# A change to a kernel

A Trainium2 kernel in raw Bass. Each change is traced through the code before it is run; then its result is given, and at the end why.

## The inputs

From the reference program:

~~~python
D_MODEL = 2048
BATCH = 1
SEQ = 256
DEPTH = 2
DEC_BATCH = 8
DEC_SEQ = 4
PAST_LEN = 2048
PAGE_SIZE = 128
N_MIXERS = 2
N_HG = (DEPTH + 1) // 2
N_GLA = DEPTH // 2
HG_KEY = 128
HG_HEADS = D_MODEL // HG_KEY
HG_VAL = D_MODEL // HG_HEADS
HG_DIM = HG_HEADS * HG_KEY
GLA_HEADS = 4
GLA_KEY_DIM = D_MODEL // 2
GLA_VAL_DIM = D_MODEL
GLA_KEY = GLA_KEY_DIM // GLA_HEADS
GLA_VAL = GLA_VAL_DIM // GLA_HEADS
GLA_RANK = 16
GLA_GATE_NORM = 16.0
GLA_IN = 2 * GLA_KEY_DIM + 2 * GLA_VAL_DIM + GLA_RANK
D_FF = 4 * D_MODEL
CHUNK = 64
ALPHA = (2.0 * DEPTH) ** 0.25
BETA = (8.0 * DEPTH) ** -0.25
EPS = 1e-5
kernel_name = "hgrn2_gla_adaln_deepnorm_step"
_drawn_inputs = setup_inputs
def setup_inputs(seed: int = 0) -> dict:
    key = jax.random.key(seed)
    ks = jax.random.split(key, 32)
    nrm = lambda k, shape, s: jax.random.normal(k, shape, jnp.float32) * s
    d_sc = D_MODEL ** -0.5
    hg_w_in = jnp.concatenate([
        nrm(ks[0], (N_HG, D_MODEL, HG_DIM), d_sc),
        nrm(ks[1], (N_HG, D_MODEL, HG_DIM), d_sc),
        nrm(ks[2], (N_HG, D_MODEL, HG_DIM), d_sc * BETA),
        nrm(ks[3], (N_HG, D_MODEL, HG_DIM), d_sc)], -1)
    gla_w_in = jnp.concatenate([
        nrm(ks[4], (N_GLA, D_MODEL, GLA_KEY_DIM), d_sc),
        nrm(ks[5], (N_GLA, D_MODEL, GLA_KEY_DIM), d_sc),
        nrm(ks[6], (N_GLA, D_MODEL, GLA_VAL_DIM), d_sc * BETA),
        nrm(ks[7], (N_GLA, D_MODEL, GLA_VAL_DIM), d_sc),
        nrm(ks[8], (N_GLA, D_MODEL, GLA_RANK), d_sc)], -1)
    return {
        "x_prompt": nrm(ks[9], (BATCH, SEQ, D_MODEL), 1.0),
        "x_sample": nrm(ks[10], (DEC_BATCH, DEC_SEQ, D_MODEL), 1.0),
        "state_hgrn": nrm(ks[11], (N_HG, DEC_BATCH, HG_HEADS, HG_KEY, HG_VAL), 0.5),
        "state_gla": nrm(ks[12], (N_GLA, DEC_BATCH, GLA_HEADS, GLA_KEY, GLA_VAL), 0.5),
        "c_prompt": nrm(ks[13], (BATCH, D_MODEL), 1.0),
        "c_sample": nrm(ks[14], (DEC_BATCH, D_MODEL), 1.0),
        "w_ada": nrm(ks[15], (DEPTH, D_MODEL, 6 * D_MODEL), d_sc * 0.5),
        "b_ada": nrm(ks[16], (DEPTH, 6 * D_MODEL), 0.02),
        "ln_w": 1.0 + nrm(ks[17], (DEPTH, 2, D_MODEL), 0.02),
        "ln_b": nrm(ks[18], (DEPTH, 2, D_MODEL), 0.02),
        "hg_w_in": hg_w_in,
        "hg_lb_raw": nrm(ks[19], (N_HG, HG_DIM), 0.5),
        "hg_norm_w": 1.0 + nrm(ks[20], (N_HG, HG_DIM), 0.02),
        "hg_w_out": nrm(ks[21], (N_HG, HG_DIM, D_MODEL), HG_DIM ** -0.5 * BETA),
        "gla_w_in": gla_w_in,
        "gla_w_gk2": nrm(ks[22], (N_GLA, GLA_RANK, GLA_KEY_DIM), GLA_RANK ** -0.5),
        "gla_b_gk": nrm(ks[23], (N_GLA, GLA_KEY_DIM), 0.1),
        "gla_norm_w": 1.0 + nrm(ks[24], (N_GLA, GLA_VAL_DIM), 0.02),
        "gla_w_out": nrm(ks[25], (N_GLA, GLA_VAL_DIM, D_MODEL), GLA_VAL_DIM ** -0.5 * BETA),
        "w_up": nrm(ks[26], (DEPTH, D_MODEL, D_FF), d_sc),
        "w_down": nrm(ks[27], (DEPTH, D_FF, D_MODEL), D_FF ** -0.5 * BETA),
    }
def setup_inputs(seed=0):
    import zlib
    import numpy as np
    out = dict(_drawn_inputs(seed))
    spreads = {}
    factors = {'hg_norm_w': 8.0, 'gla_norm_w': 8.0}
    for name, (base, spread) in spreads.items():
        noise = np.random.default_rng([zlib.crc32(name.encode()), seed]).standard_normal(out[name].shape)
        drawn = base * np.exp(spread * noise) if base else spread * noise
        out[name] = __import__('jax').numpy.asarray(drawn.astype(out[name].dtype))
    for name, factor in factors.items():
        out[name] = (out[name] * factor).astype(out[name].dtype)
    return out
~~~

## The kernel

This version passes the check below. Parts that the changes do not touch are left out, as marked.

~~~python
import numpy as np
import concourse.bass as bass
from concourse import mybir
F32 = mybir.dt.float32
F32R = mybir.dt.float32r
U8 = mybir.dt.uint8
ALU = mybir.AluOpType
ACT = mybir.ActivationFunctionType
P = 128
D = 2048
KB = D // P
TP, NB, TB = 256, 8, 4
TS = NB * TB
T = TP + TS
NSEQ = 1 + NB
DEPTH = 2
# ... lines 17 to 28 left out
class Stage:
    def __init__(self, before, iters, steps, ada=None, emptied_by="", lead=0, opening=None):
        self.before, self.iters, self.steps, self.lead = before, iters, steps, lead
# ... lines 32 to 59 left out
    def ada_tile(self, n, i):
        return self.a0 + self.lead + n * self.n_ada + i
    def first_ada(self, s):
        return sum(count for t, count in self.ada.items() if t < s)
    def emptied(self, n, p):
        e = self.emptied_by[p]
        return e, self.emptied0[e] + n * self.emptied_by.count(e) + self.emptied_by[:p + 1].count(e)
# ... lines 67 to 71 left out
        st, p = self, p - 2
# ... lines 73 to 92 left out
    def evicted(self, n, at):
        st, at = self, at - RING
        while at < 0:
            if isinstance(n, int) and n == 0:
                st = st.before
                if st is None:
# ... lines 99 to 101 left out
                n = n - 1
            at += len(st.items(n))
        kind, i = st.items(n)[at]
        if kind == "w":
# ... lines 106 to 114 stand in the diff
LOW = Stage(MLP0, 1, 4, {0: KB}, emptied_by="A")
GLA = Stage(LOW, GLA_HEADS, 24, emptied_by="AAAAVV")
GLO = Stage(GLA, 1, 32, emptied_by="V" * 8)
MLP1 = Stage(GLO, 4, 64, emptied_by="A" * 8 + "V" * 8)
# ... lines 119 to 146 left out
def build_program(nc, A):
# ... lines 148 to 151 left out
    a_hi = mem.put("a_hi", [P, KB, T], F32R)
    a_lo = mem.put("a_lo", [P, KB, T], F32R)
# ... lines 154 to 158 left out
    masks = mem.put("masks", [P, 8, P], U8)
    bmask = mem.put("bmask", [P, NB])
    b_ada_at = mem.at
    b_ada = mem.put("b_ada_t", [P, DEPTH, 6 * KB])
    lnv = mem.put("lnv", [P, 2, DEPTH, 2, KB])
    vec = mem.put("vec", [P, 56])
# ... lines 165 to 181 left out
    boot = mem.scratch([(act0, act1), (act1, end)], [
# ... lines 183 to 190 left out
    hg = mem.scratch([(half, act1), (act1, end)], common("hg") + [
        ("hg.v", [P, 2, T]), ("hg.g", [P, 2, T]), ("hg.att", [P, 2, 3, P]), ("hg.atts", [64, 2, TS]),
        ("hg.tm", [P, 2, 4, P]), ("hg.ts", [96, 4, P], F32R), ("hg.vsm", [96, 2, NB, P], F32R), ("hg.sq", [P, T]),
        ("hg.s0", [P, 2, NB, P]), ("hg.sp", [P, 2, P]), ("hg.ada", [P, 256])])
# ... lines 195 to 204 left out
    main = nc.alloc_psum_tensor("main", [P, 4, 512], F32)
    b4, b5, b6, b7 = (nc.alloc_psum_tensor(f"bank{i}", [P, 512], F32) for i in (4, 5, 6, 7))
    sems = {}
    def S(name):
        if name not in sems:
            sems[name] = nc.alloc_semaphore(name)
        return sems[name]
    raw_loaded = [S(f"raw_loaded{i}") for i in range(RING)]
    hi_ready = S("hi_ready")
    lo_ready = S("lo_ready")
    tile_done = S("tile_done")
    ada_used = S("ada_used")
    panel_read = {"A": S("panel_read_act"), "V": S("panel_read_dve")}
    act_step, dve_step, pool_step = S("act_step"), S("dve_step"), S("pool_step")
    ada_copied = S("ada_copied")
# ... lines 220 to 228 stand in the diff
    a_high = S("a_high")
    a_ready = S("a_ready")
    act_high, act_ready = S("act_high"), S("act_ready")
    z_done = S("z_done")
    z_ready = S("z_ready")
    ln_sum, ln_mean, ln_centered = S("ln_sum"), S("ln_mean"), S("ln_centered")
    ln_parts, ln_parts_out = S("ln_parts"), S("ln_parts_out")
    ln_squared, ln_var, ln_rstd, ln_scaled = S("ln_squared"), S("ln_var"), S("ln_rstd"), S("ln_scaled")
    y_turned, y_read, y_stored = S("y_turned"), S("y_read"), S("y_stored")
    y_ready = S("y_ready")
    h_terms = S("h_terms")
# ... lines 240 to 249 left out
    H, G = mixer("hg", 2, 2), mixer("gl", 4, 2)
# ... lines 251 to 269 left out
    def level_mask(L, n):
        return masks[:, L, :].unsqueeze(1).to_broadcast([P, n, P])
    def seqs(v):
        return v.rearrange("p k (b t) -> p k b t", t=TB)
    def per_token(v):
        return v.unsqueeze(3).to_broadcast([P, v.shape[1], NB, TB])
    def per_seq(v):
# ... lines 277 to 282 stand in the diff
    gl_state_out = A["new_gla_sample"][0].rearrange("b h (j k) v -> h b k j v", j=2)
    def in_register(engine, *values):
        for value in values:
            if not isinstance(value, int):
# ... lines 287 to 299 left out
    def _(sp):
        for dst, src in ((ident[:, :], A["const_ident"]), (boot["c"][0:1, :], A["c_prompt"]),
                         (boot["c"][1:NSEQ, :], A["c_sample"])):
            sp.dma_start(dst, src).then_inc(c_loaded, 16)
        for dst, src in ((boot["x"][:, 0, :], A["x_prompt"][0, 0:P, :]), (boot["x"][:, 1, :], A["x_prompt"][0, P:TP, :]),
                         (boot["x"][0:TS, 2, :], A["x_sample"].rearrange("b t d -> (b t) d"))):
            sp.dma_start(dst, src).then_inc(x_loaded, 16)
        def load(st, n, source):
            for at, (kind, i) in enumerate(st.items(n)):
                slot, _ = st.ring(n, kind, i)
                before = st.evicted(n, at)
                if before:
                    in_register(sp, before[1] + 1)
                    if not isinstance(n, int):
                        sp.wait_ge(c_loaded, 16)
                    sp.wait_ge(lo_ready if before[0] == "w" else ada_used, before[1] + 1)
# ... lines 316 to 322 stand in the diff
            for n in range(written_out):
                load(st, n, source)
            if st.iters > written_out:
                with sp.Fori(written_out, st.iters) as n:
                    load(st, n, source)
        def ada_tile(layer, kb, col):
            return w_ada[layer, kb * P:(kb + 1) * P, cols(col, ADA_W)]
# ... lines 330 to 335 stand in the diff
            p, t = HG_FIRST[i] if isinstance(n, int) and n == 0 else divmod(i, 4)
            return weights(hg_in, t * 512, n * 256 + (D, 0, 2 * D, 3 * D)[p])
        def mlp_tile(layer):
            def source(n, kind, i):
                if kind == "lead":
                    return ada_tile(1, i, 2 * ADA_W)
                if kind == "a":
                    return ada_tile(1, i // 2, n * 2 * ADA_W + (3 + i % 2) * ADA_W)
                if i < 32:
                    return weights(w_up[layer], i % 4 * 512, n * D + i // 4 * 256)
# ... lines 346 to 354 left out
        run(HG, hg_tile, written_out=2)
# ... lines 356 to 366 left out
    def _(pe):
        mm, turn = nc.tensor.matmul, nc.tensor.transpose
        def gemm(st, n, g, p, t, x_hi, x_lo, blocks=(0, 1), between=None, banks=None):
            if t == 0 and not banks:
                free = st.bank_free(n, p)
                if free:
                    pe.wait_ge(panel_read[free[0]], free[1])
            pe.wait_ge(lo_ready, st.tile(n, g) + 1)
            slot = st.split_slot(g)
            for k in range(4):
                kb = 4 * t + k
                if k == 2 and between:
                    between()
                for j in blocks:
                    out = banks[j][:, 0:T] if banks else main[:, st.bank(p) + j, 0:T]
                    hi, lo = (w[:, slot, k, j * P:(j + 1) * P] for w in (w_hi, w_lo))
                    mm(out, hi, x_hi[:, kb, :], start=kb == 0, stop=False)
                    mm(out, hi, x_lo[:, kb, :], start=False, stop=False)
                    last = mm(out, lo, x_hi[:, kb, :], start=False, stop=kb == KB - 1)
            last.then_inc(tile_done, 1)
        def ada(st, n, i, kb, bank, col, first, kind="a"):
            slot, count = st.ring(n, kind, i)
            pe.wait_ge(raw_loaded[slot], 16 * count)
# ... lines 390 to 393 left out
        def ada_turn(count, places, src):
            pe.wait_ge(ada_copied, count)
# ... lines 396 to 398 left out
        pe.wait_ge(c_loaded, 16 * 3)
        groups = 0
        def turn_samples(bank, at, src, copies=3):
# ... lines 402 to 409 left out
        def turn_group(parts):
            nonlocal groups
            if groups >= 4:
                pe.wait_ge(boot_read, groups - 3)
            for at, src, r in parts:
                last = turn(main[:, groups % 4, at:at + r], src, ident[0:r, 0:r])
            last.then_inc(boot_turned, 1)
# ... lines 417 to 430 stand in the diff
            if q >= 2 and first == 0:
                pe.wait_ge(ada_copied, q - 1)
            for kb in range(first, last):
                ada(HG, 0, KB * q + kb, kb, b6, 256 * (q % 2), kb == 0, kind="lead")
        def quarter_turn(q):
            if q >= 2:
# ... lines 437 to 477 stand in the diff
            x = hg["x"][:, L % 2]
            lhs, rhs = (hg["k"], hg["q"]) if L == 0 else (x, x)
            bank = b4 if L % 2 == 0 else b5
            if L == 0:
                pe.wait_ge(panel_read["V"], HG.emptied(n, 1)[1])
# ... lines 483 to 486 left out
                else:
                    pe.wait_ge(panel_read["A"], HG.emptied(n, 2)[1])
# ... lines 489 to 507 left out
        def hg_turn(pn, h):
            if h == 0:
                pe.wait_ge(H["kd_ready"], pn + 1)
                pe.wait_ge(panel_read["A"], HG.emptied(pn, 2)[1])
# ... lines 512 to 514 left out
            for j, (src, t) in enumerate([("v", 0), ("v", 1), ("k", 0), ("k", 1)]):
                src = hg["v"] if src == "v" else hg["x"][:, 1]
                last = turn(b6[:, j * P:(j + 1) * P], src[:, h, t * P:(t + 1) * P], ident[:, :])
            last.then_inc(H["turned"], 1)
        def hg_sample_turn(pn):
            pe.wait_ge(mod_ready, 5 + pn)
            for j, (src, h) in enumerate([("v", 0), ("v", 1), ("k", 0), ("k", 1)]):
                src = hg["v"] if src == "v" else hg["x"][:, 1]
# ... lines 523 to 569 left out
        def hg_step(n, s, own, prev):
# ... lines 571 to 594 left out
            if own:
                if s in HG.ada:
                    first = HG.first_ada(s)
# ... lines 598 to 610 left out
        def out_projection(st, tail, event, after=None):
# ... lines 612 to 620 left out
        def hgo_ada(s):
            if s in HGO.ada:
                first = HGO.first_ada(s)
# ... lines 624 to 630 left out
            elif s == 28:
                pe.wait_ge(mod_ready, ADA_HGO)
                ada_turn(ADA_HGO + 1, [b7[:, 0:P], b7[:, P:2 * P]], hg["ada"])
        def layer_norm(i, event, filler=None):
# ... lines 635 to 637 left out
            mm(b4[:, 0:T], ones[:, :], mu[:, :], start=True, stop=True).then_inc(ln_mean, 1)
# ... lines 639 to 647 left out
            mm(b4[:, 0:T], ones[:, :], rstd[:, :], start=True, stop=True).then_inc(ln_var, 1)
# ... lines 649 to 653 left out
        def ln1_ada(first, last):
            if first == 0:
                pe.wait_ge(mod_ready, ADA_MLP0 + MLP0.iters - 1)
            for i in range(first, last):
                ada(LOW, 0, i, i, b6, 0, i == 0)
        def mlp(st, event, with_ada):
            for n in range(st.iters):
                for s in range(64):
# ... lines 662 to 668 left out
                    if with_ada and s in st.ada:
                        if s == 0 and n > 0:
                            pe.wait_ge(mod_ready, ADA_MLP0 - 1 + n)
                        first = st.first_ada(s)
                        for i in range(first, first + st.ada[s]):
                            kb, c = divmod(i, 2)
# ... lines 675 to 682 left out
        pe.wait_ge(mod_ready, ADA_LN0 - 1)
# ... lines 684 to 687 left out
        def gl_level(n, L, prev):
# ... lines 689 to 691 left out
            if L == 0:
                pe.wait_ge(panel_read["A"], GLA.emptied(n, 1)[1])
# ... lines 694 to 710 left out
        def gl_gate(n, j, prev):
            if j == 0:
                if prev:
                    pe.wait_ge(G["ps_read"], 2 * n)
                else:
                    pe.wait_ge(panel_read["A"], LOW.emptied(0, 0)[1])
# ... lines 717 to 721 left out
        def gl_turn_v(n, t):
            if t == 0:
                pe.wait_ge(panel_read["A"], GLA.emptied(n, 3)[1])
                pe.wait_ge(G["level_read"], 9 * n + 3)
                pe.wait_ge(mod_ready, ADA_LOW)
# ... lines 727 to 868 left out
    def _(act):
        tally = Tally(act, act_step)
        step = tally.step
        F = nc.scalar.activation
        def cast(st, n, g):
            slot, count = st.ring(n, "w", g)
            act.wait_ge(raw_loaded[slot], 16 * count)
            if not isinstance(n, int) or st.tile(n, g) >= SPLIT:
                act.wait_ge(tile_done, st.tile(n, g) - (SPLIT - 1))
            F(w_hi[:, st.split_slot(g)].rearrange("p k n -> p (k n)"), raw[:, slot, :], ACT.Copy).then_inc(hi_ready, 1)
        def panel_done(st, n, g):
            act.wait_ge(tile_done, st.tile(n, g) + 1)
        def h_chunk(e, first, c):
            if c >= 2:
                act.wait_ge(a_ready, 4 * e + c - 1)
            for i in range(4):
                kb = 4 * c + i
# ... lines 886 to 888 left out
            act.wait_ge(a_float, 4 * first + c + 1)
            act.wait_ge(a_sample, 4 * first + c + 1)
            F(a_hi[:, 4 * c:4 * c + 4, :], ln["h"][:, c % 2], ACT.Copy).then_inc(a_high, 1)
        def split_h(e, first, src_base, after_first=None):
            for c in range(4):
# ... lines 894 to 896 left out
                h_chunk(e, first, c)
        def split_o(c):
            F(a_hi[:, 4 * c:4 * c + 4, :], o_buf[:, 4 * c:4 * c + 4, :], ACT.Copy).then_inc(a_high, 1)
        rows = boot["rows"]
        boots = [
            (rows[0:96, 0, :], A["b_ada"][0].rearrange("(r c) -> r c", c=P)),
            (rows[0:96, 1, :], A["b_ada"][1].rearrange("(r c) -> r c", c=P)),
            (rows[0:64, 2, :], A["ln_w"].rearrange("l i (r c) -> (l i r) c", c=P)),
            (rows[64:128, 2, :], A["ln_b"].rearrange("l i (r c) -> (l i r) c", c=P)),
            (rows[0:16, 3, :], A["hg_lb_raw"][0].rearrange("(r c) -> r c", c=P)),
# ... lines 907 to 918 stand in the diff
        act.wait_ge(lb_ready, 1)
        F(lbv[:, 0, :], lbv[:, 0, :], ACT.Exp).then_inc(lb_exp, 1)
# ... lines 921 to 938 stand in the diff
            F(x, x, ACT.Ln, bias=ones[:, 0:1]).then_inc(M["silu_soft"], 1)
        def silu_exp(M, count, x):
            act.wait_ge(M["silu_lin"], count)
            F(x, x, ACT.Exp).then_inc(M["silu_exp"], 1)
# ... lines 943 to 963 left out
        def head_rstd(M, wait, src, width):
            act.wait_ge(M["summed"], wait)
            step(F(rstd[:, :], src[:, 0:T], ACT.Ln, scale=1.0 / width, bias=eps[:, :]))
# ... lines 967 to 971 left out
                          ).then_inc(H["s0_loaded"][h], 16)
        def hg_ada_copy(used, count, bank=b5):
            act.wait_ge(ada_used, used)
# ... lines 975 to 983 stand in the diff
            act.wait_ge(H["gate_lin"], n + 1)
            for h in range(2):
                last = F(hg["k"][:, h], hg["x"][:, 0, h], ACT.Exp, bias=lbv[:, 1, cols(2 * n + h, 1)])
            last.then_inc(H["k_ready"], 1)
        def hg_bounded_gate(n):
            act.wait_ge(H["gate_mix"], n + 1)
            step(F(hg["suf"][:, :, :], hg["suf"][:, :, :], ACT.Exp))
            F(hg["suf"][:, :, :], hg["suf"][:, :, :], ACT.Ln, bias=ones[:, 0:1]).then_inc(H["gate_soft"], 1)
        def hg_step(n, s, own, prev):
            pn = n - 1
            if prev:
# ... lines 995 to 1002 left out
                elif s in (3, 4):
                    h = s - 3
                    act.wait_ge(H["turned"], 2 * pn + h + 1)
                    F(hg["tm"][:, h].rearrange("p a c -> p (a c)"), b6[:, :], ACT.Copy).then_inc(H["turned_read"], 1)
                    if h == 0:
                        act.wait_ge(H["s_turned"], pn + 1)
                        F(hg["ts"].rearrange("p a c -> p (a c)"), b7[0:96, :], ACT.Copy).then_inc(H["s_turned_read"], 1)
                elif s in (5, 7):
# ... lines 1011 to 1015 left out
                    F(hg["sq"][:, :], b7[:, 0:T], ACT.Square).then_inc(H["o_read"], 1)
# ... lines 1017 to 1021 left out
                if s == 7:
                    act.wait_ge(H["ps_done"], pn + 1)
                    F(hg["sp"].rearrange("p h v -> p (h v)"), b4[:, 0:256], ACT.Copy).then_inc(H["ps_read"], 1)
# ... lines 1025 to 1035 left out
                    for h in range(2):
                        act.wait_ge(H["s_stored"][h], 16 * (pn + 1))
                        hg_load(n, h)
            if own:
# ... lines 1040 to 1046 stand in the diff
                elif s == 8:
                    hg_ada_copy(HG.ada_tile(n, KB), ADA_HG + n)
                    panel_done(HG, n, 7)
                    silu_soft(H, hg["q"][:, :, :], panel(HG, 1))
                elif s == 9:
                    silu_exp(H, 2 * n + 1, hg["q"][:, :, :])
                elif s == 12:
                    panel_done(HG, n, 11)
                    F(hg["v"][:, :, :], panel(HG, 2), ACT.Copy).then_inc(panel_read["A"], 1)
                if s >= 10:
                    level_exp(H, hg, n, s - 9)
        def hg_iteration(n):
            for s in range(16):
                cast(HG, n, s + AHEAD)
                hg_step(n, s, True, True)
            panel_done(HG, n, 15)
            act.wait_ge(H["o_ready"], 2 * n)
# ... lines 1064 to 1074 stand in the diff
            panel_done(HG, 0, HG_FIRST.index((2, 3)))
            F(hg["v"][:, 0, :], b4[:, 0:T], ACT.Copy)
            F(hg["v"][:, 1, :], b5[:, 0:T], ACT.Copy).then_inc(panel_read["A"], 1)
# ... lines 1078 to 1087 stand in the diff
        hg_opening()
        tally.start("hg_act")
        with act.Fori(1, HG_PAIRS) as n:
            tally.at(n, 1)
            hg_iteration(n)
        tally.end(HG_PAIRS - 1)
        def out_projection(st, tail):
# ... lines 1095 to 1097 left out
            for s in range(32):
# ... lines 1099 to 1101 left out
                if s == 5:
                    (act.wait_ge(H["o_ready"], 16) if st is HGO else act.wait_ge(G["o_ready"], GLA_HEADS))
# ... lines 1104 to 1106 left out
        def out_first(st):
            act.wait_ge(*((H["o_ready"], 14) if st is HGO else (G["o_ready"], GLA_HEADS - 1)))
        out_first(HGO)
        out_projection(HGO, lambda s: hg_step(HG_PAIRS, s, False, True))
        def filler_copy(used, count):
            act.wait_ge(ada_used, used)
            act.wait_ge(ada_turned, count - 1)
            F(mlp_b["ada"][:, 0:256], b6[:, 0:256], ACT.Copy).then_inc(ada_copied, 1)
        def layer_norm(i, e, after_first=None):
# ... lines 1116 to 1120 left out
            F(rstd[:, :], b5[:, 0:T], ACT.Copy).then_inc(ln_parts_out, 1)
# ... lines 1122 to 1126 left out
        def mlp(st, e, n, with_ada, last_n=False):
            for s in range(64):
                if not (last_n and s + AHEAD >= 64):
                    cast(st, n, s + AHEAD)
                if s % 4 == 0 and 4 <= s <= 32:
# ... lines 1132 to 1136 left out
                    F(r, panel(st, p), ACT.Relu).then_inc(panel_read["A"], 1)
                    act.wait_ge(panel_read["A"], st.emptied(n, p)[1])
                    F(act_hi[:, 2 * p:2 * p + 2, :], r, ACT.Square).then_inc(act_high, 1)
                if with_ada and s == 49:
                    act.wait_ge(ada_used, st.ada_tile(n, st.n_ada))
                    act.wait_ge(ada_turned, ADA_MLP0 - 1 + n)
                    F(mlp_b["ada"][:, :], b4[:, :], ACT.Copy).then_inc(ada_copied, 1)
# ... lines 1144 to 1154 left out
        def gl_state_copy(n, j):
            act.wait_ge(G["ps_done"], 2 * n + j + 1)
            F(gl["sp"][:, :], b6[:, :], ACT.Copy).then_inc(G["ps_read"], 1)
# ... lines 1158 to 1160 left out
        def gl_step(n, s, own, prev):
            pn = n - 1
            if prev:
# ... lines 1164 to 1172 left out
                if s == 5:
                    act.wait_ge(G["or_done"], pn + 1)
                    F(gl_os, b7[:, :], ACT.Copy).then_inc(G["or_read"], 1)
# ... lines 1176 to 1179 left out
                for v, at in enumerate((6, 7, 8, 9)):
                    if s == at:
                        act.wait_ge(G["o_done"], 4 * pn + v + 1)
                        F(o_buf[:, cols(4 * pn + v, 1), 0:TP].rearrange("p a t -> p (a t)"), (b7, b6)[v % 2][:, 0:TP],
                          ACT.Copy).then_inc(G["o_read"], 1)
# ... lines 1185 to 1190 left out
            if own:
# ... lines 1192 to 1201 left out
                if s == 5:
# ... lines 1203 to 1205 left out
                    F(gl["q"][:, :, :], panel(GLA, 0), ACT.Copy, scale=GLA_K ** -0.5).then_inc(panel_read["A"], 1)
                elif s == 8:
                    panel_done(GLA, n, 7)
                    F(gl["k"][:, :, :], panel(GLA, 1), ACT.Copy).then_inc(panel_read["A"], 1)
                elif s in (12, 16):
                    j = (s - 12) // 4
                    panel_done(GLA, n, s - 1)
                    F(gl["v"][:, 2 * j:2 * j + 2, :], panel(GLA, 2 + j), ACT.Copy).then_inc(panel_read["A"], 1)
# ... lines 1214 to 1220 left out
                if s == 18:
                    for t in range(2):
                        act.wait_ge(G["turned"], 3 * n + t + 1)
                        F(gl["vt"][:, t, :], (b6, b7)[t][:, :], ACT.Copy).then_inc(G["turned_read"], 1)
                elif s == 19:
                    key_exp(G, gl, n)
                elif s == 20:
                    act.wait_ge(G["s_turned"], 2 * n + 1)
                    F(gl["vs"][:, :], b6[0:96, :], ACT.Copy).then_inc(G["s_turned_read"], 1)
                elif s == 21:
                    act.wait_ge(G["turned"], 3 * n + 3)
                    F(gl["kt"].rearrange("p t j c -> p (t j c)"), b5[:, :], ACT.Copy).then_inc(G["turned_read"], 1)
                    act.wait_ge(G["s_turned"], 2 * n + 2)
                    F(gl["ks"].rearrange("p j c -> p (j c)"), b7[0:96, 0:256], ACT.Copy).then_inc(G["s_turned_read"], 1)
# ... lines 1235 to 1250 left out
        F(gl["low"][:, :], main[:, LOW.bank(0) + 1, 0:T], ACT.Copy).then_inc(panel_read["A"], 1)
# ... lines 1252 to 1277 left out
    def _(dve):
        tally = Tally(dve, dve_step)
        step = tally.step
        V = nc.vector
        def split(st, n, g):
            slot, _ = st.ring(n, "w", g)
            dve.wait_ge(hi_ready, st.tile(n, g) + 1)
            s = st.split_slot(g)
            V.tensor_tensor(w_lo[:, s].rearrange("p k n -> p (k n)"), raw[:, slot, :],
                            w_hi[:, s].rearrange("p k n -> p (k n)").bitcast(F32), ALU.subtract).then_inc(lo_ready, 1)
# ... lines 1288 to 1291 left out
        def sample_h(c):
# ... lines 1293 to 1295 left out
            V.tensor_tensor(h, h, per_token(c0[:, k, 1:NSEQ]), ALU.add).then_inc(a_sample, 1)
        def mod_update(layer, block0, groups, count, src):
            dve.wait_ge(ada_turned, count)
            for i in range(groups):
                out = mod[:, layer, cols(block0 + 8 * i, 8), :].rearrange("p (j s) q -> p s j q", s=2)
                bias = b_ada[:, layer, cols(block0 + 8 * i, 8)].rearrange("p (j s) -> p s j", s=2)
                for s_ in range(2):
                    ps = src[i][:, s_ * P:(s_ + 1) * P].rearrange("p (j q) -> p j q", q=32)[:, :, 0:NSEQ]
                    last = V.tensor_tensor(out[:, s_], ps, bias[:, s_].unsqueeze(2).to_broadcast([P, 4, NSEQ]), ALU.add)
            last.then_inc(mod_ready, 1)
        V.memset(c_t[:, :, :], 0.0).then_inc(c_set, 1)
        dve.wait_ge(boot_turned, 1)
        V.tensor_copy(boot["c_f"].rearrange("p k q -> p (k q)"), main[:, 0, 0:KB * NSEQ]).then_inc(boot_read, 1)
        dve.wait_ge(c_exp, 1)
        ce = boot["c_e"][:, :, :]
        step(V.tensor_scalar(ce, ce, 1.0, None, ALU.add))
# ... lines 1312 to 1336 stand in the diff
        step(V.reciprocal(lbv[:, 1, :], lbv[:, 0, :]))
        step(V.tensor_tensor(lbv[:, 0, :], lbv[:, 0, :], lbv[:, 1, :], ALU.mult))
        step(V.tensor_tensor(lbv[:, 1, :], lbv[:, 0, :], lbv[:, 0, :], ALU.subtract))
        step(V.tensor_scalar(lbv[:, 0, :], lbv[:, 1, :], 0.0, 1.0 - 1e-6, ALU.max, ALU.min))
        V.tensor_scalar(lbv[:, 3, :], lbv[:, 0, :], LB_LEAST, None, ALU.max).then_inc(lb_ready, 1)
        dve.wait_ge(lb_logs, 1)
        step(V.tensor_scalar(lbv[:, 3, :], lbv[:, 0, :], LB_LEAST, -1e30, ALU.is_lt, ALU.mult))
        step(V.tensor_tensor(lbv[:, 2, :], lbv[:, 2, :], lbv[:, 3, :], ALU.add))
        def quarter_update(q):
            dve.wait_ge(ada_turned, q + 1)
            k = slice(4 * q, 4 * q + 4)
            out = mod[:, 0, 0:2 * KB, :].rearrange("p (m k) c -> p m k c", m=2)[:, :, k, :].rearrange(
                "p m (j s) c -> p s m j c", s=2)
            bias = b_ada[:, 0, 0:2 * KB].rearrange("p (m k) -> p m k", m=2)[:, :, k].rearrange(
                "p m (j s) -> p s m j", s=2)
            for s_ in range(2):
                at = 256 * (q % 2) + P * s_
# ... lines 1354 to 1373 stand in the diff
        def silu_lin(M, count, x, src):
            dve.wait_ge(M["silu_soft"], count)
            V.scalar_tensor_tensor(out=x, in0=src, scalar=0.0, in1=x, op0=ALU.min, op1=ALU.subtract
                                   ).then_inc(M["silu_lin"], 1)
        def silu_mul(M, count, x, src, st, n, p):
            dve.wait_ge(M["silu_exp"], count)
            V.tensor_tensor(x, x, src, ALU.mult).then_inc(panel_read["V"], 1)
            dve.wait_ge(panel_read["V"], st.emptied(n, p)[1])
# ... lines 1382 to 1410 left out
        def sample_split(M, count, parts):
            dve.wait_ge(M["s_turned_read"], count)
# ... lines 1413 to 1430 left out
        def hg_gate(n):
            t1, t2, pre, suf = hg["x"][:, 0], hg["x"][:, 1], hg["pre"], hg["suf"]
            dve.wait_ge(H["gate_log"], n + 1)
            step(V.scalar_tensor_tensor(out=pre[:, :, :], in0=t1, scalar=0.0, in1=t2, op0=ALU.min,
                                        op1=ALU.subtract))
            V.tensor_tensor(t1, pre[:, :, :], t1, ALU.subtract).then_inc(H["gate_lin"], 1)
            for h in range(2):
                last = V.tensor_scalar(t2[:, h], pre[:, h], lbv[:, 1, cols(2 * n + h, 1)], None, ALU.add)
            step(last)
            for h in range(2):
                last = V.tensor_scalar(pre[:, h], t2[:, h], lbv[:, 2, cols(2 * n + h, 1)], None, ALU.max)
            step(last)
            for h in range(2):
                last = V.scalar_tensor_tensor(out=suf[:, h], in0=t2[:, h], scalar=lbv[:, 2, cols(2 * n + h, 1)],
                                              in1=pre[:, h], op0=ALU.min, op1=ALU.subtract)
            last.then_inc(H["gate_mix"], 1)
# ... lines 1447 to 1450 left out
        def hg_step(n, s, own, prev):
# ... lines 1452 to 1489 left out
            if own:
# ... lines 1491 to 1501 left out
                if s == 13:
                    mod_update(0, 8 * n + 2 * KB, 1, ADA_HG + n, [b7])
        def hg_iteration(n):
            for s in range(16):
                split(HG, n, s + AHEAD)
                hg_step(n, s, True, True)
            silu_lin(H, 2 * n + 2, hg["g"][:, :, :], panel(HG, 3))
        def hg_opening():
# ... lines 1510 to 1525 stand in the diff
        tally.start("hg_dve")
        with dve.Fori(1, HG_PAIRS) as n:
            tally.at(n, 1)
            hg_iteration(n)
        tally.end(HG_PAIRS - 1)
        def residual(st, n, p, layer, gate, j):
            src = panel(st, p)
            for i in range(2):
                kb = 2 * j + i
                V.scalar_tensor_tensor(out=z[:, kb, 0:TP], in0=src[:, i, 0:TP], scalar=mod[:, layer, gate * KB + kb, 0:1],
                                       in1=z[:, kb, 0:TP], op0=ALU.mult, op1=ALU.add)
            k = slice(gate * KB + 2 * j, gate * KB + 2 * j + 2)
            V.tensor_tensor(seqs(zs[:, :, :]), seqs(src[:, :, TP:T]), per_token(mod[:, layer, k, 1:NSEQ]), ALU.mult
                            ).then_inc(panel_read["V"], 1)
            dve.wait_ge(panel_read["V"], st.emptied(n, p)[1])
            zk = z[:, 2 * j:2 * j + 2, TP:T]
            V.tensor_tensor(zk, zk, zs[:, :, :], ALU.add).then_inc(z_done, 1)
# ... lines 1543 to 1565 left out
        def layer_norm(i, e):
            layer, which = divmod(i, 2)
# ... lines 1568 to 1601 left out
        def mlp(st, e, n, layer, with_ada, last_n=False):
            for s in range(64):
# ... lines 1604 to 1612 left out
                if s % 4 == 0 and s > 32:
                    if s == 36:
                        dve.wait_ge(z_ready, 1 if st is MLP0 else 3)
# ... lines 1616 to 1743 left out
        for g in range(12):
# ... lines 1745 to 1747 left out
            V.tensor_copy(yout[0:r, i, c * 512:(c + 1) * 512], main[0:r, g % 4, :]).then_inc(y_read, 1)
    @block.gpsimd
    def _(pool):
        nc.gpsimd.memset(ones[:, :], 1.0)
        nc.gpsimd.memset(eps[:, :], EPS).then_inc(boot_set, 1)
        def sums(M, buf, n, steps_before):
            for L in range(1, 9):
# ... lines 1755 to 1757 left out
                nc.gpsimd.tensor_tensor(suf1, suf1, last_of(pre2), ALU.add).then_inc(pool_step, 1)
                pool.wait_ge(pool_step, steps_before + 8 * n + L)
                nc.gpsimd.tensor_tensor(pre2, pre2, last_of(pre1), ALU.add).then_inc(M["sums_ready"], 1)
        pool_steps = 0
        def step(instruction):
            nonlocal pool_steps
            pool_steps += 1
            instruction.then_inc(pool_step, 1)
            pool.wait_ge(pool_step, pool_steps)
        def feature_sum(i, before):
            for j in range(8):
                pool.wait_ge(z_done, before + j + 1)
                for kb in (2 * j, 2 * j + 1):
                    if kb == 0:
                        continue
                    first = z[:, 0, :] if kb == 1 else mu[:, :]
                    add = nc.gpsimd.tensor_tensor(mu[:, :], first, z[:, kb, :], ALU.add)
                    if kb < KB - 1:
                        step(add)
            add.then_inc(ln_sum, 1)
# ... lines 1778 to 1794 left out
            sums(G, gl, n, before_gla)
        pool_steps += 8 * GLA_HEADS
        feature_sum(2, z_before[GLO])
        affine(2)
# ... lines 1799 to 1805 stand in the diff
    def step(self, instruction):
        self.count += 1
        instruction.then_inc(self.sem, 1)
        self.engine.wait_ge(self.sem, self.count + self.turn)
    def start(self, name):
        self.name, self.before = name, self.count
    def at(self, n, first):
        self.turn = n * STEPS[self.name] - first * STEPS[self.name]
    def end(self, iterations):
        assert self.count - self.before == STEPS[self.name], (self.name, self.count - self.before)
        self.count, self.turn = self.before + iterations * STEPS[self.name], 0
# ... lines 1817 to 1822 left out
def shape_constants():
    s, t = np.arange(P)[:, None], np.arange(P)[None, :]
    masks = np.zeros((P, 8, P), np.float32)
    masks[:, 0] = s == t
    for L in range(1, 8):
        m = 1 << (L - 1)
        masks[:, L] = (s // (2 * m) == t // (2 * m)) & (s // m % 2 == 0) & (t // m % 2 == 1)
    bmask = (np.arange(P)[:, None] % TS // TB == np.arange(NB)[None, :]).astype(np.float32)
# ... lines 1831 to 1845 left out
~~~

## The check

Each version is built for the chip and then run in the instruction-level simulator with its race detector on. The run must end, and the outputs must be finite and agree with the reference within bounds. A version can fail by a data race, a semaphore race, a deadlock, NaN or inf, wrong values, a read of memory that it has not written, or a refusal by the build. The simulator fills memory that was never written with NaN and refuses most reads of bytes that still belong to an earlier tile.

## Change 1, to the kernel above

~~~diff
--- before.py
+++ after.py
@@ -106,9 +106,12 @@
             return kind, st.tile(n, i)
         return kind, st.a0 + i if kind == "lead" else st.ada_tile(n, i)
 HG_FIRST = [(p, t) for t in range(4) for p in range(3)] + [(3, t) for t in range(4)]
-HG_OPENING = [item for q in range(4) for item in (
-    [("lead", KB * q + i) for i in range(KB)] + [("w", 3 * q + i) for i in range(3)])] + [
-    ("w", g) for g in range(12, 16)] + [("a", i) for i in range(KB)]
+def lead_tiles(chunk, first=0, last=KB):
+    return [("lead", KB * chunk + i) for i in range(first, last)]
+def first_weights(first, last):
+    return [("w", g) for g in range(first, last)]
+HG_OPENING = (lead_tiles(0) + lead_tiles(1) + first_weights(0, 4) + lead_tiles(2, 0, 8) + first_weights(4, 6) +
+              lead_tiles(2, 8) + first_weights(6, 9) + lead_tiles(3) + first_weights(9, 16) + [("a", i) for i in range(KB)])
 HG = Stage(None, HG_PAIRS, 16, {3: 3, 4: 3, 5: 3, 6: 3, 7: 4}, "AVAV", lead=4 * KB, opening=HG_OPENING)
 HGO = Stage(HG, 1, 32, {1: 4, 2: 4, 3: 4, 4: 4, 9: 4, 14: 4, 19: 4, 24: 4}, emptied_by="V" * 8)
 MLP0 = Stage(HGO, 4, 64, {s: 4 for s in range(0, 48, 6)}, "A" * 8 + "V" * 8, lead=KB)
@@ -220,9 +223,9 @@
     ada_turned = S("ada_turned")
     mod_ready = S("mod_ready")
     boot_loaded, boot_set = S("boot_loaded"), S("boot_set")
-    c_loaded, x_loaded = S("c_loaded"), S("x_loaded")
+    c_loaded, x_loaded, masks_loaded = S("c_loaded"), S("x_loaded"), S("masks_loaded")
     boot_turned, boot_read = S("boot_turned"), S("boot_read")
-    c_set = S("c_set")
+    c_set, masks_set = S("c_set"), S("masks_set")
     c_exp, c_ready, lb_exp, lb_ready, lb_logs = S("c_exp"), S("c_ready"), S("lb_exp"), S("lb_ready"), S("lb_logs")
     a_float = S("a_float")
     a_sample = S("a_sample")
@@ -277,6 +280,8 @@
         return v.unsqueeze(2).to_broadcast([P, v.shape[1], NSEQ])
     def panel(st, p, n=2):
         return main[:, st.bank(p):st.bank(p) + n, 0:T]
+    def first_panel(p):
+        return main[:, 2 - 2 * p:4 - 2 * p, 0:T]
     hg_state = A["state_hgrn"][0].rearrange("b h k v -> h k b v")
     hg_state_out = A["new_hgrn_sample"][0].rearrange("b h k v -> h k b v")
     gl_state = A["state_gla"][0].rearrange("b h (j k) v -> h b k j v", j=2)
@@ -316,7 +321,7 @@
                 dst = raw[:, slot, :]
                 if kind == "w":
                     dst = dst.rearrange("p (k n) -> p k n", k=4)
-                elif kind == "lead" and st is HG:
+                elif kind == "lead" and st is HG and i >= 2 * KB:
                     dst = dst.rearrange("p (m x) -> p m x", m=2)
                 sp.dma_start(dst, source(n, kind, i)).then_inc(raw_loaded[slot], 16)
         def run(st, source, written_out=1):
@@ -330,6 +335,8 @@
         def hg_tile(n, kind, i):
             if kind == "lead":
                 q, kb = divmod(i, KB)
+                if q < 2:
+                    return ada_tile(0, kb, q * D)
                 return w_ada[0, kb * P:(kb + 1) * P, 0:2 * D].rearrange("p (m x) -> p m x", m=2)[:, :, cols(512 * q, 512)]
             if kind == "a":
                 return ada_tile(0, i, n * ADA_W + 2 * D)
@@ -417,14 +424,14 @@
             groups += 1
         rows = boot["rows"]
         turn_group([(NSEQ * kb, boot["c"][0:NSEQ, kb * P:(kb + 1) * P], NSEQ) for kb in range(KB)])
-        pe.wait_ge(boot_loaded, 16 * BOOT_LOADS)
-        turn_group([(0, rows[0:96, 0, :], 96), (96, rows[0:96, 1, :], 96)])
-        turn_group([(0, rows[:, 2, :], P), (P, rows[0:56, 3, :], 56)])
         pe.wait_ge(x_loaded, 16 * 3)
         for i in range(3):
             r = P if i < 2 else TS
             for c in range(4):
                 turn_group([(r * j, boot["x"][0:r, i, (4 * c + j) * P:(4 * c + j + 1) * P], r) for j in range(4)])
+        pe.wait_ge(boot_loaded, 16 * BOOT_LOADS)
+        turn_group([(0, rows[0:96, 0, :], 96), (96, rows[0:96, 1, :], 96)])
+        turn_group([(0, rows[:, 2, :], P), (P, rows[0:56, 3, :], 56)])
         pe.wait_ge(c_ready, 1)
         pe.wait_ge(boot_set, 1)
         def quarter_ada(q, first, last):
@@ -437,41 +444,52 @@
                 pe.wait_ge(mod_ready, q - 1)
             at = 256 * (q % 2)
             ada_turn(q + 1, [b7[:, at:at + P], b7[:, at + P:at + 2 * P]], boot["ada"])
+        first_banks = [(main[:, 2], main[:, 3]), (main[:, 0], main[:, 1]), (b4, b5), (main[:, 2], main[:, 3])]
         def first_gemm(g, between=None):
             p, t = HG_FIRST[g]
             if g == 0:
                 pe.wait_ge(boot_read, 15)
             if p == 0:
                 pe.wait_ge(a_ready, t + 1)
-            gemm(HG, 0, g, p, t, a_hi, a_lo, banks=(b4, b5) if p == 2 else None, between=between)
+            if g == HG_FIRST.index((3, 0)):
+                pe.wait_ge(panel_read["A"], HG.emptied(0, 0)[1])
+            gemm(HG, 0, g, p, t, a_hi, a_lo, banks=first_banks[p], between=between)
         def hg_opening():
-            quarter_ada(0, 0, KB)
-            quarter_turn(0)
-            for q in range(1, 4):
-                quarter_ada(q, 0, 6)
-                first_gemm(3 * q - 3)
-                quarter_ada(q, 6, 9)
-                first_gemm(3 * q - 2)
-                quarter_ada(q, 9, 12)
-                first_gemm(3 * q - 1)
-                quarter_ada(q, 12, KB)
+            for q in range(2):
+                quarter_ada(q, 0, KB)
                 quarter_turn(q)
+            first_gemm(0)
+            quarter_ada(2, 0, 4)
+            first_gemm(1)
+            quarter_ada(2, 4, 8)
+            first_gemm(2)
+            quarter_ada(2, 8, 10)
+            first_gemm(3)
+            quarter_ada(2, 10, 13)
+            first_gemm(4)
+            quarter_ada(2, 13, KB)
+            quarter_turn(2)
+            first_gemm(5)
+            quarter_ada(3, 0, 7)
+            first_gemm(6)
+            quarter_ada(3, 7, KB)
+            quarter_turn(3)
+            first_gemm(7)
+            first_gemm(8)
             def own_ada(first, last):
                 for i in range(first, last):
                     ada(HG, 0, i, i, b7, 256, i == 0)
             for g in range(9, 14):
                 first_gemm(g)
+            own_ada(0, 7)
             hg_level(0, 0, False)
-            own_ada(0, 3)
             first_gemm(14)
+            own_ada(7, 11)
             hg_level(0, 1, False)
-            own_ada(3, 6)
             first_gemm(15, lambda: hg_level(0, 2, False))
-            own_ada(6, 9)
+            own_ada(11, KB)
             hg_level(0, 3, False)
-            own_ada(9, 12)
             hg_level(0, 4, False)
-            own_ada(12, KB)
             hg_level(0, 5, False)
             ada_turn(ADA_HG, [b7[:, 0:P], b7[:, P:2 * P]], hg["ada"])
         def hg_level(n, L, prev):
@@ -907,12 +925,13 @@
             (rows[16:32, 3, :], A["hg_norm_w"][0].rearrange("(r c) -> r c", c=P)),
             (rows[32:48, 3, :], A["gla_norm_w"][0].rearrange("(r c) -> r c", c=P)),
             (rows[48:56, 3, :], A["gla_b_gk"][0].rearrange("(r c) -> r c", c=P)),
-            (boot["masks"][:, :, :], A["const_masks"]), (bmask[:, :], A["const_bmask"]),
         ]
         assert len(boots) == BOOT_LOADS
         for dst, src in boots:
             act.dma_start(dst, src).then_inc(boot_loaded, 16)
         nc.scalar.preload_act_table_set("natural_log_exp_and_others")
+        for dst, src in ((boot["masks"][:, :, :], A["const_masks"]), (bmask[:, :], A["const_bmask"])):
+            act.dma_start(dst, src).then_inc(masks_loaded, 16)
         act.wait_ge(boot_set, 1)
         act.wait_ge(boot_read, 1)
         F(boot["c_e"][:, :, :], boot["c_f"][:, :, :], ACT.Exp, scale=-1.0).then_inc(c_exp, 1)
@@ -921,18 +940,33 @@
         act.wait_ge(lb_ready, 2)
         F(lbv[:, 1, :], lbv[:, 0, :], ACT.Ln, scale=-1.0, bias=ones[:, 0:1])
         F(lbv[:, 2, :], lbv[:, 3, :], ACT.Ln).then_inc(lb_logs, 1)
-        for q in range(4):
+        def quarter_copy(q):
             act.wait_ge(ada_used, KB * (q + 1))
             if q:
                 act.wait_ge(ada_turned, q)
             F(boot["ada"][:, :], b6[:, 256 * (q % 2):256 * (q % 2) + 256], ACT.Copy).then_inc(ada_copied, 1)
-            cast(HG, 0, 3 * q)
-            if q == 0:
-                act.wait_ge(boot_turned, 15)
+        def quarter_h(q):
             act.wait_ge(h_terms, q + 1)
             h_chunk(0, 0, q)
-            cast(HG, 0, 3 * q + 1)
-            cast(HG, 0, 3 * q + 2)
+        quarter_copy(0)
+        quarter_copy(1)
+        cast(HG, 0, 0)
+        act.wait_ge(boot_turned, 13)
+        quarter_h(0)
+        cast(HG, 0, 1)
+        quarter_h(1)
+        for g in range(2, 6):
+            cast(HG, 0, g)
+        quarter_copy(2)
+        cast(HG, 0, 6)
+        quarter_h(2)
+        cast(HG, 0, 7)
+        cast(HG, 0, 8)
+        quarter_copy(3)
+        cast(HG, 0, 9)
+        quarter_h(3)
+        cast(HG, 0, 10)
+        cast(HG, 0, 11)
         def silu_soft(M, x, src):
             step(F(x, src, ACT.Abs))
             step(F(x, x, ACT.Exp, scale=-1.0))
@@ -975,9 +1009,9 @@
             if not isinstance(count, int) or count > ADA_HG:
                 act.wait_ge(ada_turned, count - 1)
             F(hg["ada"][:, :], bank[:, 0:256], ACT.Copy).then_inc(ada_copied, 1)
-        def hg_gate(n, done):
+        def hg_gate(n, done, src):
             panel_done(HG, n, done)
-            F(hg["x"][:, 0], panel(HG, 0), ACT.Copy).then_inc(panel_read["A"], 1)
+            F(hg["x"][:, 0], src, ACT.Copy).then_inc(panel_read["A"], 1)
             act.wait_ge(panel_read["A"], HG.emptied(n, 0)[1])
             gate_soft(H, hg, n)
         def hg_keys(n):
@@ -1040,7 +1074,7 @@
                 if s == 5:
                     if prev:
                         act.wait_ge(H["s_turned"], pn + 1)
-                    hg_gate(n, 3)
+                    hg_gate(n, 3, panel(HG, 0))
                 elif s == 6:
                     hg_keys(n)
                     hg_bounded_gate(n)
@@ -1064,11 +1098,11 @@
             silu_soft(H, hg["g"][:, :, :], panel(HG, 3))
         def hg_opening():
             cast(HG, 0, 12)
-            hg_gate(0, HG_FIRST.index((0, 3)))
+            hg_gate(0, HG_FIRST.index((0, 3)), first_panel(0))
             cast(HG, 0, 13)
             hg_keys(0)
             panel_done(HG, 0, HG_FIRST.index((1, 3)))
-            silu_soft(H, hg["q"][:, :, :], panel(HG, 1))
+            silu_soft(H, hg["q"][:, :, :], first_panel(1))
             hg_bounded_gate(0)
             cast(HG, 0, 14)
             silu_exp(H, 1, hg["q"][:, :, :])
@@ -1078,10 +1112,11 @@
             cast(HG, 0, 15)
             for L in range(1, 7):
                 level_exp(H, hg, 0, L)
-                if 3 <= L <= 5:
-                    cast(HG, 0, 13 + L)
+                if L >= 5:
+                    cast(HG, 0, 11 + L)
             for h in range(2):
                 hg_load(0, h)
+            cast(HG, 0, 18)
             hg_ada_copy(HG.ada_tile(0, KB), ADA_HG, b7[:, 256:512])
             panel_done(HG, 0, 15)
             silu_soft(H, hg["g"][:, :, :], panel(HG, 3))
@@ -1312,25 +1347,25 @@
         step(V.reciprocal(ce, ce))
         dve.wait_ge(c_set, 1)
         V.tensor_tensor(c_t[:, :, 0:NSEQ], boot["c_f"][:, :, :], ce, ALU.mult).then_inc(c_ready, 1)
-        dve.wait_ge(boot_turned, 2)
-        for layer in range(2):
-            last = V.tensor_copy(b_ada[:, layer, :], main[:, 1, 96 * layer:96 * layer + 96])
-        last.then_inc(boot_read, 1)
-        dve.wait_ge(boot_read, 2)
-        V.tensor_scalar(b_ada[:, :, KB:3 * KB], b_ada[:, :, KB:3 * KB], 1.0, None, ALU.add)
-        step(V.tensor_scalar(b_ada[:, :, 4 * KB:6 * KB], b_ada[:, :, 4 * KB:6 * KB], 1.0, None, ALU.add))
-        dve.wait_ge(boot_turned, 3)
-        V.tensor_copy(lnv.rearrange("p a l i k -> p (a l i k)"), main[:, 2, 0:P])
-        step(V.tensor_copy(vec[:, :], main[:, 2, P:P + 56]))
-        V.tensor_copy(masks[:, :, :], boot["masks"][:, :, :]).then_inc(boot_read, 1)
         for i in range(3):
             r = P if i < 2 else TS
             for c in range(4):
-                g = 3 + 4 * i + c
+                g = 1 + 4 * i + c
                 dve.wait_ge(boot_turned, g + 1)
                 V.tensor_scalar(z[:, 4 * c:4 * c + 4, i * P:i * P + r],
                                 main[:, g % 4, 0:4 * r].rearrange("p (k t) -> p k t", k=4), ALPHA, None, ALU.mult
                                 ).then_inc(boot_read, 1)
+        dve.wait_ge(boot_turned, 14)
+        for layer in range(2):
+            last = V.tensor_copy(b_ada[:, layer, :], main[:, 1, 96 * layer:96 * layer + 96])
+        last.then_inc(boot_read, 1)
+        dve.wait_ge(boot_read, 14)
+        V.tensor_scalar(b_ada[:, :, KB:3 * KB], b_ada[:, :, KB:3 * KB], 1.0, None, ALU.add)
+        step(V.tensor_scalar(b_ada[:, :, 4 * KB:6 * KB], b_ada[:, :, 4 * KB:6 * KB], 1.0, None, ALU.add))
+        dve.wait_ge(boot_turned, 15)
+        V.tensor_copy(lnv.rearrange("p a l i k -> p (a l i k)"), main[:, 2, 0:P])
+        V.tensor_copy(vec[:, :], main[:, 2, P:P + 56]).then_inc(boot_read, 1)
+        dve.wait_ge(boot_read, 15)
         step(V.tensor_tensor(lbv[:, 1, :], vec[:, 0:KB], vec[:, 0:KB], ALU.max))
         V.tensor_tensor(lbv[:, 0, :], vec[:, 0:KB], lbv[:, 1, :], ALU.subtract).then_inc(lb_ready, 1)
         dve.wait_ge(lb_exp, 1)
@@ -1354,20 +1389,41 @@
                 ps = b7[:, at:at + P].rearrange("p (m j c) -> p m j c", m=2, c=32)[:, :, :, 0:NSEQ]
                 last = V.tensor_tensor(out[:, s_], ps, bias[:, s_].unsqueeze(3).to_broadcast([P, 2, 2, NSEQ]), ALU.add)
             last.then_inc(mod_ready, 1)
-            dve.wait_ge(mod_ready, q + 1)
+        def quarter_terms(q, count):
+            k = slice(4 * q, 4 * q + 4)
+            dve.wait_ge(mod_ready, count)
             V.tensor_scalar(c1[:, k, :], mod[:, 0, KB + 4 * q:KB + 4 * q + 4, :], 1.0 / ALPHA, None, ALU.mult)
             V.tensor_copy(c0[:, k, :], mod[:, 0, k, :]).then_inc(h_terms, 1)
-        dve.wait_ge(boot_read, 15)
-        for q in range(4):
-            quarter_update(q)
-            split(HG, 0, 3 * q)
             dve.wait_ge(h_terms, q + 1)
+        def quarter_h(q):
             if q >= 2:
                 dve.wait_ge(a_ready, q - 1)
             sample_h(q)
             low_part(0, q, ln["h"][:, q % 2])
-            split(HG, 0, 3 * q + 1)
-            split(HG, 0, 3 * q + 2)
+        mod_update(0, 0, 1, 1, [b7[:, 0:256]])
+        mod_update(0, KB, 1, 2, [b7[:, 256:512]])
+        quarter_terms(0, 2)
+        quarter_terms(1, 2)
+        split(HG, 0, 0)
+        quarter_h(0)
+        split(HG, 0, 1)
+        quarter_h(1)
+        for g in range(2, 6):
+            split(HG, 0, g)
+        quarter_update(2)
+        quarter_terms(2, 3)
+        split(HG, 0, 6)
+        quarter_h(2)
+        split(HG, 0, 7)
+        split(HG, 0, 8)
+        quarter_update(3)
+        quarter_terms(3, 4)
+        split(HG, 0, 9)
+        quarter_h(3)
+        split(HG, 0, 10)
+        split(HG, 0, 11)
+        dve.wait_ge(masks_loaded, 16 * 2)
+        V.tensor_copy(masks[:, :, :], boot["masks"][:, :, :]).then_inc(masks_set, 1)
         dve.wait_ge(a_ready, 4)
         V.memset(hg["att"][:, :, :, :], 0.0).then_inc(H["att_set"], 1)
         V.memset(hg["atts"][:, :, :], 0.0).then_inc(H["att_set"], 1)
@@ -1510,16 +1566,18 @@
             split(HG, 0, 12)
             hg_gate(0)
             split(HG, 0, 13)
-            silu_lin(H, 1, hg["q"][:, :, :], panel(HG, 1))
+            silu_lin(H, 1, hg["q"][:, :, :], first_panel(1))
             hg_gates(0)
+            silu_mul(H, 1, hg["q"][:, :, :], first_panel(1), HG, 0, 1)
             split(HG, 0, 14)
-            silu_mul(H, 1, hg["q"][:, :, :], panel(HG, 1), HG, 0, 1)
             split(HG, 0, 15)
+            dve.wait_ge(masks_set, 1)
             for L in range(1, 7):
                 level_mul(H, hg, 0, L)
                 hg_read(0, L - 1, False)
-                if 3 <= L <= 5:
-                    split(HG, 0, 13 + L)
+                if L >= 5:
+                    split(HG, 0, 11 + L)
+            split(HG, 0, 18)
             mod_update(0, 2 * KB, 1, ADA_HG, [b7])
             silu_lin(H, 2, hg["g"][:, :, :], panel(HG, 3))
         hg_opening()
@@ -1799,7 +1857,7 @@
         feature_sum(3, z_before[MLP1] + 8 * (MLP1.iters - 1))
     block.__exit__(None, None, None)
 STEPS = {"hg_act": 9, "hg_dve": 6, "gl_act": 7, "gl_dve": 3, "mlp0_dve": 8, "mlp1_dve": 8}
-BOOT_LOADS = 10
+BOOT_LOADS = 8
 class Tally:
     def __init__(self, engine, sem):
         self.engine, self.sem, self.count, self.turn = engine, sem, 0, 0
~~~

### Trace

1. Hunks in order.
 - `HG_OPENING`: the load order becomes lead 0-31, w0-3, lead 32-39, w4-5, lead 40-47, w6-8, lead 48-63, w9-15, a0-15.
 - Semaphores `masks_loaded` and `masks_set` are added.
 - `first_panel(p)` is added: p=0 is main 2:4, p=1 is main 0:2.
 - SP: leads below 32 become plain 1024-column tiles.
 - PE: x transposes go before rows transposes; `first_banks`; a new interleave of ada, gemm and levels.
 - ACT: the mask DMAs get their own semaphore; `quarter_copy` and `quarter_h` are split; `hg_gate` takes `src`; casts 16-18 move.
 - DVE: boot order, `mod_update` for chunks 0 and 1 from halves of b7, a later `masks` copy, `silu_mul` ahead of split 14.
 - `BOOT_LOADS` becomes 8.

2. Boot groups. Group 0 is c (bank 0), groups 1-12 are x, 13 and 14 are rows (banks 13%4=1 and 14%4=2). DVE reads `main[:, g % 4]` with `g = 1 + 4 * i + c`, then banks 1 and 2. `boot_read` goes 1, 13, 14, 15. Group 13 waits for 10, so group 9, the previous user of bank 1, has been read; group 14 waits for 11. `boot_read` 14 precedes the in-place adds on `b_ada`, and 15 precedes the reads of `vec`. The boots list minus two entries has eight, matching the constant. This closes.

3. ACT now waits `boot_turned` 13 where it waited 15. Could `quarter_h(0)` overwrite rows still being transposed? ACT earlier waits `lb_ready` 1, which DVE gives only after `dve.wait_ge(boot_turned, 15)`. Closed by that chain.

4. Chunk layout. Lead i=0..15 loads columns 0..1023 (blocks 0-7); i=16..31 loads from D (blocks 16-23). `mod_update(0, 0, ...)` and `mod_update(0, KB, ...)` write those blocks with the (j s) order that the 1024-wide ada tiles use. `quarter_terms(0, 2)` and `(1, 2)` take blocks 0-3 and 4-7, with scales 16-23. Quarters 2 and 3 keep the two-part form, under `i >= 2 * KB`. `mod_ready` still totals four, and the waits are 2, 3, 4. Values agree.

5. Banks of the first gemms. Panel 0 is in main 2,3, panel 1 in 0,1, panel 2 in b4,b5. g=0 waits `boot_read` 15, so all boot reads of main are over. g=12 (panel 3) reuses 2,3 after `panel_read["A"]` 1, raised by the only read of panel 0, the copy in `hg_gate`. `panel(HG, 3)` is read from `st.bank(3)`; with the p-2 reuse rule that is main 2,3.
 Next iteration: panel 0 writes main 0,1, which the opening gave to panel 1, last read by DVE in `silu_mul`. Does PE wait for that? `hg_level(0, 0, False)` holds `pe.wait_ge(panel_read["V"], HG.emptied(n, 1)[1])` before any n=1 gemm. Closed. Levels in b4 wait for the copy of panel 2 through `panel_read["A"]`.

6. Deadlock, opening. PE runs chunk 0, turn 0, chunk 1, turn 1, w0. ACT runs copy 0, copy 1, cast 0, h0, cast 1, h1, casts 2-5, copy 2. Cast 5 needs `tile_done` 5-(SPLIT-1); PE finishes w4 (count 5) before `quarter_turn(2)`, which needs copy 2. w6 waits `a_ready` 3; ACT reaches h2 after copy 2, before copy 3. Cast 8 needs 8-(SPLIT-1) and PE reaches 7 before the rest of chunk 3, so SPLIT of 2 or more suffices. The SPLIT and RING values are left out. Leads are consumed in index order, so `ada_used` counts hold.

7. Deadlock, late part. w12 needs gate 0, which needs `tile_done` 10: met by w9. `silu_mul` needs `silu_exp`, after cast 14; cast 14 needs 14-(SPLIT-1), and nothing there needs level 0. `own_ada(0, 7)` needs loads that may evict w14 or w15; splits 14 and 15 follow `silu_mul` without waiting for a level. Casts 16 and 17 at L=5 and 6 and cast 18 need consumed `a` tiles; `own_ada(11, KB)` precedes level 3. Cast 18 stands before `hg_ada_copy` on ACT and split 18 before `mod_update` on DVE, in matching order. No cycle.

8. Bank b7 around chunks 0 and 1. `quarter_turn(0)` writes columns 0:256, and DVE reads them in `mod_update(0, 0, 1, 1, [b7[:, 0:256]])` after `ada_turned` 1. `quarter_turn(1)` writes 256:512. What holds it behind that read? Its `mod_ready` wait stands under `if q >= 2:`; `ada_copied` 2 comes from ACT, which waits only on `ada_used` and `ada_turned`. Formerly `first_gemm(0)` with its `a_ready` wait stood between; that ordering is gone. The inner lines of `ada_turn` are left out.
 The bytes are disjoint, so no value is damaged in the model, but the Trainium skill's PSUM page says two engines on one bank and quadrant at one time collide even at disjoint columns. In time, 16 further 512 KiB loads and their matmuls lie between turn 0 and turn 1, while DVE only has to finish the boot arithmetic, so overlap in execution is unlikely. A detector that demands bank ordering would object; one that compares bytes or actual overlap would not. Left open.

9. Bank b6. `quarter_ada(1)` follows `quarter_turn(0)`, which waits `ada_copied` 1, so the ACT copy is over; `quarter_ada(2)` likewise follows copy 2. `quarter_turn(2)` follows w3 (`a_ready` 2) and `quarter_turn(3)` follows w6 (`a_ready` 3), so their b7 reads are ordered. `own_ada` follows w9 with `a_ready` 4, after update 3. Closed.

10. Masks. DVE waits `masks_loaded` 32 and copies after split 11; `masks_set` precedes the levels. `bmask` rides the same wait. The late copy lengthens the life of `boot["masks"]`: ACT writes `hg["x"]` after `tile_done` 10, which proves split 9, not the copy. Whether those scratch ranges overlap depends on left-out lines (boot's list and `common`), as does an overlap with `ln["h"]`. The DVE memsets of `hg["att"]` follow on the same engine, with no wait on the copy between.

11. Weighing. Values, counts, panel reuse and waits close. Two risks remain: the unordered same-bank access to b7 at `quarter_turn(1)`, far apart in time and in different bytes, and the longer life of `boot["masks"]` in unseen scratch. Neither is shown to touch the same bytes. The riskiest new access, n=1 panel 0 over the opening's panel 1, closes at the `panel_read["V"]` wait of level 0. The forecast is a narrow pass; a data race is the alternative.

Verdict before the run: it passes the check (chance of passing: 56 in 100).

### Result

The version failed with a data race.

~~~text
PsumBankConflict: PSUM bank conflict (core 0): PE WRITE(bank7) and the earlier DVE READ(bank7) both use PSUM bank 7, partitions 0-31, and nothing orders them: the earlier instruction is DVE instruction #34 and engine PE is only synchronized with DVE instructions through #30.
Prior Instruction I-25356 : DVE TensorTensor out=[dt.float32@mod_55_set+9:[[1728, 128], [18, 4], [1, 9]]] in=[dt.float32@bank7_set+128:[[512, 128], [32, 4], [1, 9]], dt.float32@b_ada_t_60_set+1:[[192, 128], [2, 4], [0, 9]]] op=AluOpType.add  update:S[mod_ready]++1
Current Instruction I-3295 :  PE Matmult wait:S[ada_copied]>=2 out=[dt.float32@bank7_set+256:[[512, 128], [1, 128]]] in=[dt.float32@ident_56_set:[[128, 128], [1, 128]], dt.float32@boot_ada_79_set:[[256, 128], [1, 128]]] start_tensor_calc=True stop_tensor_calc=True is_transpose=True tile_size=(128, 128) tile_position=(0, 0) 
~~~

## Trying a fix

Step 8 found this: the PE transpose after `ada_copied` 2 writes `bank7` from column 256, unordered after DVE #34, the `mod_update` half read at column 128; PE is synchronized only through #30. `quarter_turn(q)` must wait for `mod_ready` q, every earlier bank read.

~~~diff
--- before.py
+++ after.py
@@ -441,6 +441,6 @@
                 ada(HG, 0, KB * q + kb, kb, b6, 256 * (q % 2), kb == 0, kind="lead")
         def quarter_turn(q):
-            if q >= 2:
-                pe.wait_ge(mod_ready, q - 1)
+            if q:
+                pe.wait_ge(mod_ready, q)
             at = 256 * (q % 2)
             ada_turn(q + 1, [b7[:, at:at + P], b7[:, at + P:at + 2 * P]], boot["ada"])
~~~

Turn 1 now follows `mod_ready` 1, raised by the last DVE read of turn 0. Counts 2 and 3 are already implied by `a_ready` 2 and 3 before turns 2 and 3, so they add no cycle. DVE reaches its first `mod_update` from boot events that precede chunk 1. The remaining risk is a hidden fault, chiefly the longer life of `boot["masks"]` in scratch whose placement is not printed. A pass is more likely than not. Chance of passing: 72 in 100.

The patched version passed the check.

The run confirms that the added wait removes the reported conflict and that no further fault shows in this check; the patched version was not run on a chip. The patch cures the fault: q = 1 gains the missing order, while q = 2 and 3 gain nothing new. It gives up only the overlap of PE's second turn with DVE's chunk 0 update. That update waits not only for boot events but also for `ada_turned` 1, which turn 0 raises before chunk 1 on PE, so the new wait still closes no cycle. The printed lines show no other place to mend.

## Why change 1 failed

The rule that decides the case is in the Trainium skill's PSUM page: engines must be kept apart by bank and quadrant, not by address. Before the change, `first_gemm(0)` stood between the two turns, and its `pe.wait_ge(a_ready, t + 1)` held PE until chunk 0's h was made, which needs `h_terms` and so the update. On a chip, overlap in time would raise `PSUM_COLLISION` and could corrupt the read.

The trace in hindsight. Step 8 found the exact pair and the lost `a_ready` wait, then set them aside: "The bytes are disjoint, so no value is damaged in the model" and "overlap in execution is unlikely". The bytes are indeed disjoint, but that is the wrong test, and the timing was assumed. The result shows that the check reports an unordered PSUM bank conflict as a data race. Elapsed time between instructions is not an order: the chunk 1 leads and their matmuls wait on nothing that follows DVE's read of b7.

Step 8's "Left open" should have been a finding, and step 11's "Neither is shown to touch the same bytes" used the wrong test for PSUM. Step 11's "Values, counts, panel reuse and waits close" was false of the waits, since turn 1 had none that covered the read. Tracing `ada_copied` 2 back through `quarter_copy(1)` already showed no wait on that DVE read; ACT's earlier waits on DVE, such as `lb_ready` 2, all come before it.

Step 11's second risk, the longer life of `boot["masks"]`, is left unchanged by the repair. The patched version passed, so the check met no fault there; this settles nothing about a chip. The counts in steps 2, 5, 6 and 9 stand on recount.

To carry over. When a reordering moves an instruction away from between two accesses to one PSUM bank and quadrant, check whether its waits also held the second access behind another engine's access to that bank and quadrant. Disjoint columns or a long gap in time do not replace that order.
